# A change to a kernel

A Trainium2 kernel in raw Bass. Each change is traced through the code before it is run; then its result is given, and at the end why.

## The inputs

From the reference program:

~~~python
D_MODEL = 1024
BATCH = 1
SEQ = 512
DEPTH = 2
A_HEADS = 4
A_NOPE = 64
A_ROPE = 32
A_V = 64
Q_LORA = 192
KV_LORA = 128
ROPE_THETA = 10000.0
B_HEADS = 4
B_DIM = 64
DILATED_PATTERNS = ((128, 1), (512, 4), (2048, 16))
DIL_BLOCK = 128
C_HEADS = 4
C_DIM = 64
IDX_HEADS = 8
IDX_DIM = 32
IDX_TOPK_MAX = 256
D_HEADS = 4
D_QK = 32
D_V = 64
BRANCH_WIDTH = 256
MIX_WIDTH = 4 * BRANCH_WIDTH
NUM_BUCKETS = 32
MAX_DISTANCE = 2048
BIAS_HEADS = B_HEADS + C_HEADS + D_HEADS
Q_BLOCK = 128
NEG_INF = -1e30
EPS = 1e-6
SPLIT_SIZES = (
    Q_LORA, KV_LORA, A_ROPE, BRANCH_WIDTH,
    BRANCH_WIDTH, BRANCH_WIDTH, BRANCH_WIDTH, BRANCH_WIDTH,
    BRANCH_WIDTH, BRANCH_WIDTH, BRANCH_WIDTH, IDX_HEADS * IDX_DIM, IDX_DIM, IDX_HEADS, BRANCH_WIDTH,
    2 * D_HEADS * D_QK, 2 * D_HEADS * D_QK, D_HEADS * D_V, BRANCH_WIDTH,
)
IN_COLS = sum(SPLIT_SIZES)
kernel_name = "hybrid_mla_dilated_dsa_diff_parallel_heads"
_drawn_inputs = setup_inputs
def setup_inputs(seed: int = 0) -> dict:
    key = jax.random.key(seed)
    ks = jax.random.split(key, 12)
    nrm = jax.random.normal
    return {
        "x": nrm(ks[0], (BATCH, SEQ, D_MODEL), jnp.float32),
        "w_in": nrm(ks[1], (DEPTH, D_MODEL, IN_COLS), jnp.float32) * D_MODEL ** -0.5,
        "w_out": nrm(ks[2], (DEPTH, MIX_WIDTH, D_MODEL), jnp.float32) * MIX_WIDTH ** -0.5,
        "norm_pre": 1.0 + 0.05 * nrm(ks[3], (DEPTH, D_MODEL), jnp.float32),
        "norm_post": 1.0 + 0.05 * nrm(ks[4], (DEPTH, D_MODEL), jnp.float32),
        "mla_q_norm": 1.0 + 0.05 * nrm(ks[5], (DEPTH, Q_LORA), jnp.float32),
        "mla_kv_norm": 1.0 + 0.05 * nrm(ks[6], (DEPTH, KV_LORA), jnp.float32),
        "mla_w_uq": nrm(ks[7], (DEPTH, Q_LORA, A_HEADS * (A_NOPE + A_ROPE)), jnp.float32) * Q_LORA ** -0.5,
        "mla_w_ukv": nrm(ks[8], (DEPTH, KV_LORA, A_HEADS * (A_NOPE + A_V)), jnp.float32) * KV_LORA ** -0.5,
        "diff_lambda": 0.1 * nrm(ks[9], (DEPTH, 4, D_QK), jnp.float32),
        "diff_subln": 1.0 + 0.05 * nrm(ks[10], (DEPTH, D_V), jnp.float32),
        "rel_bias": 0.5 * nrm(ks[11], (NUM_BUCKETS, BIAS_HEADS), jnp.float32),
    }
def setup_inputs(seed=0):
    import zlib
    import numpy as np
    out = dict(_drawn_inputs(seed))
    spreads = {}
    factors = {'mla_q_norm': 3.823}
    for name, (base, spread) in spreads.items():
        noise = np.random.default_rng([zlib.crc32(name.encode()), seed]).standard_normal(out[name].shape)
        drawn = base * np.exp(spread * noise) if base else spread * noise
        out[name] = jnp.asarray(drawn.astype(out[name].dtype))
    for name, factor in factors.items():
        out[name] = (out[name] * factor).astype(out[name].dtype)
    return out
~~~

## The kernel

This version passes the check below. Parts that the changes do not touch are left out, as marked.

~~~python
from contextlib import ExitStack
import numpy as np
import concourse.bass as bass
from concourse import mybir
F32 = mybir.dt.float32
F32R = mybir.dt.float32r
ALU = mybir.AluOpType
ACT = mybir.ActivationFunctionType
AX_X = mybir.AxisListType.X
P = 128
DEPTH, SEQ, DM = 2, 512, 1024
NB = SEQ // P
KC = DM // P
HD = 64
HEADS = 4
A_QK, A_ROPE, QL, KVL = 96, 32, 192, 128
# ... lines 17 to 20 left out
EPS = 1e-6
# ... lines 22 to 52 left out
GO_W = DM // NGO
# ... lines 54 to 57 left out
SEL_BLOCKS = (3, 2, 1)
N_CONSTS = 12
TOPK_ROUNDS = 3 * TOPK // 8
BRANCHES = "DBCA"
# ... lines 62 to 71 stand in the diff
TOFF = [sum(P * (NB - k) for k in range(kb)) for kb in range(NB)]
HEAD_UNITS = [("u", 0), ("u", 1), ("unit", "cv", 0), ("u", 2), ("unit", "cv", 1), ("u", 3), ("unit", "cv", 2),
              ("unit", "cv", 3)]
FIRST_START = [("hmean", 0), ("hnorm", 0), ("u", 0), ("hmean", 1), ("half", 0), ("hnorm", 1), ("hmean", 2), ("u", 1),
               ("unit", "cv", 0), ("hnorm", 2), ("hmean", 3), ("half", 1), ("u", 2), ("unit", "cv", 1), ("hnorm", 3),
               ("half", 2), ("u", 3), ("unit", "cv", 2), ("half", 3), ("unit", "cv", 3)]
NEXT_START = [
# ... lines 79 to 81 left out
    [("u", 1), 3, ("hmean", 3), ("half", 0), ("unit", "cv", 0), ("half", 1), ("u", 2), ("hnorm", 3), ("unit", "cv", 1),
     ("half", 2), ("u", 3), ("unit", "cv", 2), ("half", 3), ("unit", "cv", 3)]
]
SCHEDULE = """
# ... lines 86 to 105 stand in the diff
    rounds = 0
    for words in SCHEDULE.replace("\n", ",").split(","):
        words = words.split()
        if not words:
            continue
        step = tuple(int(w) if w.isdigit() else w for w in words)
# ... lines 112 to 122 left out
        for tb in range(NB):
# ... lines 124 to 127 left out
SEQUENCE = sequence()
def units_of(step):
    k = step[0]
    if k == "u":
        return ["dve", "dve"]
    if k == "unit":
# ... lines 134 to 140 stand in the diff
    if k == "aup_head":
        return ["dve"]
    if k == "aup":
        return ["dve", "act"]
# ... lines 145 to 153 left out
UNIT_AT, UNIT_READER, UNIT_HIGH, UNIT_TURNED = {}, [], [], []
for _s in STEPS:
    UNIT_AT[_s] = len(UNIT_READER)
# ... lines 157 to 159 left out
NU = len(UNIT_READER)
def emptied(n, who):
    full, rest = divmod(n + 1, NU)
    return full * UNIT_READER.count(who) + UNIT_READER[:rest].count(who)
# ... lines 164 to 170 stand in the diff
NS_IDX = IDXH * (NB - 1)
NSJ = NB * sum(MAPS)
S_AT = [NB * sum(MAPS[:j]) for j in range(NJ + 1)]
NS = NS_IDX + NSJ
# ... lines 175 to 197 left out
    at = {("u", 2): [1], ("unit", "cv", 3): [2], ("y01",): [NGI + 3], ("y", 0): [NG]}
# ... lines 199 to 209 left out
def trunk(nc, x, w_in, w_out, norm_pre, norm_post, mla_q_norm, mla_kv_norm, mla_w_uq, mla_w_ukv,
# ... lines 211 to 217 left out
    with ExitStack() as ctx:
# ... lines 219 to 225 left out
        def at(name, room_name, shape, dt, skip=0):
            return nc.alloc_sbuf_tensor_at(name, shape, dt, offset=arena[room_name] + skip)
        KB = 1024
# ... lines 229 to 255 left out
        mix = at("mix", "uT", [P, 2, KC, SEQ], F32R)
        gate = at("gate", "gate", [P, KC, SEQ], F32)
        probs = [at(f"probs{i}", f"probs{i}", [P, PACK], F32) for i in range(4)]
        turned = [at(f"turned{i}", f"turned{i}", [P, PACK], F32) for i in range(2)]
# ... lines 260 to 267 left out
        staging = at("staging", "staging", [P, 2, 2, SEQ], F32R)
        tokq = [at(f"tokq{i}", "staging", [P, HEADS, A_QK], F32, skip=1536 * i) for i in range(2)]
        tokk = [at(f"tokk{i}", "staging", [P, HEADS, A_QK], F32, skip=3072 + 1536 * i) for i in range(2)]
        ropet = at("ropet", "staging", [P, HEADS, A_ROPE], F32, skip=6144)
# ... lines 272 to 282 stand in the diff
        mask = at("mask", "mask", [P, SEQ], F32)
        latq = at("latq", "latent", [P, 2, SEQ], F32)
        wuq = at("wuq", "wuq", [P, 2, HEADS * A_QK], F32)
        wukv = at("wukv", "wukv", [P, HEADS * P], F32)
# ... lines 287 to 298 left out
        wide = [at(f"wide{i}", "wide", [P, NB, 2, HD], F32, skip=2 * KB * i) for i in range(2)]
        tiny_at = [arena["small"]]
        def tiny(name, shape):
            n = (4 * int(np.prod(shape[1:])) + 31) // 32 * 32
            t = nc.alloc_sbuf_tensor_at(name, shape, F32, offset=tiny_at[0])
            tiny_at[0] += n
            assert tiny_at[0] <= top[0]
            return t
        ident = tiny("ident", [P, P])
# ... lines 308 to 310 left out
        best = tiny("best", [P, 8])
        negmax = tiny("negmax", [P, 4, 2, NB])
        sums = tiny("sums", [P, 4, 2, NB])
        inv = tiny("inv", [P, 4, 2, NB])
# ... lines 315 to 321 stand in the diff
        asum = tiny("asum", [P, 2, NB])
        lamdot = tiny("lamdot", [P, DEPTH, 2])
        neglam = tiny("neglam", [P, DEPTH])
        subln = tiny("subln", [P, DEPTH])
        gq = tiny("gq", [P, DEPTH, 2])
        gkv = tiny("gkv", [P, DEPTH])
        bank = ctx.enter_context(nc.psum_tensor("bank", [P, 8, 512], F32))
        WORK, SCORE, TURN, PV = 0, 2, 5, 7
        gspread = bank[:, TURN:TURN + 2, :].rearrange("p b c -> p (b c)")
        def unit_bank(n):
            l, i = divmod(n, NU)
            if UNIT_TURNED[i]:
                return SCORE + i % 2
            if i == NU - 1:
                return WORK + 1
            return WORK + (l * (NU - sum(UNIT_TURNED)) + i - sum(UNIT_TURNED[:i])) % 2
        def sem(name):
            return ctx.enter_context(nc.semaphore(name))
# ... lines 340 to 346 left out
        h_updated, h_stored = sem("h_updated"), sem("h_stored")
        gpre_loaded, gpost_loaded, a_loaded = sem("gpre_loaded"), sem("gpost_loaded"), sem("a_loaded")
        w_loaded = [sem(f"w_loaded{i}") for i in range(SLOTS)]
        w_high_done, w_low_done = sem("w_high_done"), sem("w_low_done")
        half_loaded, half_high, half_low = sem("half_loaded"), sem("half_high"), sem("half_low")
        grow_loaded, gspread_ready = sem("grow_loaded"), sem("gspread_ready")
        squares_summed, means_ready, roots_ready = sem("squares_summed"), sem("means_ready"), sem("roots_ready")
        u_ready = sem("u_ready")
        unit_ready, high_written = sem("unit_ready"), sem("high_written")
        emptied_by = {"act": sem("emptied_by_act"), "dve": sem("emptied_by_dve")}
        parts_stored = [sem(f"parts_stored{i}") for i in range(2)]
        stack_loaded = [sem(f"stack_loaded{i}") for i in range(len(STACKED))]
        scores_ready, relu_done, index_added = sem("scores_ready"), sem("relu_done"), sem("index_added")
        select_done, bias_ready = sem("select_done"), sem("bias_ready")
        shifted, exp_done, probs_ready = sem("shifted"), sem("exp_done"), sem("probs_ready")
        asum_stored, asum_loaded = sem("asum_stored"), sem("asum_loaded")
# ... lines 363 to 369 stand in the diff
        vector_step, lam_exp = sem("vector_step"), sem("lam_exp")
        out_stored = sem("out_stored")
        def wait_unit_emptied(eng, n):
            who = UNIT_READER[n % NU]
            eng.wait_ge(emptied_by[who], emptied(n, who))
        def wait_w_loaded(eng, g):
            eng.wait_ge(w_loaded[g % SLOTS], 16 * sum(len(GROUPS[i % NG][1]) if i % NG < NGI else 1
                                                      for i in range(g % SLOTS, g + 1, SLOTS)))
        def wait_w_used(eng, g):
            l, i = divmod(g, NG)
            if i < NGI:
                eng.wait_ge(unit_ready, l * NU + LAST_UNIT[i] + 1)
            else:
                eng.wait_ge(y_ready, y_count(l, i - NGI, NB - 1))
        def jobs_scored(l, j):
# ... lines 385 to 394 stand in the diff
        ctx.enter_context(nc.allow_non_contiguous_dma(reason="norm weights of a few hundred elements, turned"))
        block = ctx.enter_context(nc.Block())
        @block.sync
        def _(sp):
# ... lines 399 to 416 left out
            def spread(row, n):
# ... lines 418 to 543 left out
        def _(pool):
# ... lines 545 to 567 left out
            for l, step in SEQUENCE:
# ... lines 569 to 572 left out
                if step[0] == "fill":
# ... lines 574 to 579 left out
                    for q in range(1, NB):
                        ins = nc.gpsimd.tensor_tensor(buf[:, POFF[q]:POFF[q] + WID[q]],
# ... lines 582 to 585 left out
        def _(act):
# ... lines 587 to 622 left out
            for l, step in SEQUENCE:
# ... lines 624 to 628 left out
                if (l, step) in ((0, ("hnorm", 0)), (0, ("u", 0))):
                    half = int(kind == "u")
                    ks, w = slice(4 * half, 4 * half + 4), WIDTH[0]
                    act.wait_ge(w_loaded[0] if half else half_loaded, 16 * len(GROUPS[0][1]))
                    nc.scalar.activation(w_high[:, 0, ks, 0:w], w_raw[:, 0, ks, 0:w], ACT.Copy
                                         ).then_inc(w_high_done if half else half_high, 1)
# ... lines 635 to 638 left out
                if kind == "unit":
                    name, c = step[1:]
                    n = l * NU + UNIT_AT[step]
                    b = bank[:, unit_bank(n), :]
                    scale = {"qi": 1 / 16, "dq": DQK ** -0.5, "cqq": HD ** -0.5, "bq": HD ** -0.5}.get(name, 1.0)
                    if step[1:] in STACKED:
                        s = STACKED.index(step[1:])
# ... lines 646 to 652 stand in the diff
                        act.wait_ge(scores_ready, l * NS + NS_IDX + S_AT[4])
                    act.wait_ge(unit_ready, n + 1)
                    if name in ("cv", "dv", "bv"):
                        v = values[1] if name == "cv" else values[0]
                        if name == "cv":
                            nc.scalar.activation(wi[:, c, :], b[:, 256:264], ACT.Copy)
                        nc.scalar.activation(v[:, c, :], b[:, 0:256], ACT.Copy).then_inc(emptied_by["act"], 1)
                    elif step[1:] == ("cq", 0):
                        nc.scalar.activation(latq[:, 0, :], b, ACT.Copy).then_inc(emptied_by["act"], 1)
                    elif step[1:] == ("cq", 1):
                        nc.scalar.activation(latq[0:96, 1, :], b[0:96, :], ACT.Copy)
                        nc.scalar.activation(kidx[64:96, :], b[96:128, :], ACT.Copy)
                        nc.scalar.activation(kidx[0:32, :], b[96:128, :], ACT.Copy).then_inc(high_written, 1)
                    elif name == "ckv":
                        nc.scalar.activation(latkv[:], b, ACT.Copy).then_inc(emptied_by["act"], 1)
# ... lines 668 to 689 left out
                if kind == "scores":
                    j = step[1]
                    for i in range(step[2], step[3]):
# ... lines 693 to 695 left out
                        nc.scalar.activation(pr, pr, ACT.Exp, bias=negmax[:, j % 4, m, q:q + 1], scale=-1.0,
                                             accum_out=sums[:, j % 4, m, q:q + 1]).then_inc(exp_done, 1)
                if kind == "turn":
                    j, kb = step[1:]
                    jj = l * NJ + j
                    if kb == 0 and jj >= 2:
                        ll, before = divmod(jj - 2, NJ)
                        act.wait_ge(pv_ready, ll * NPV + PV_OF[before] + 1)
                    if kb == 0 and j == 0 and l > 0:
                        act.wait_ge(u_ready, (l + 1) * NB)
                    t = jj * NB + kb
                    w = P * (NB - kb)
# ... lines 708 to 723 stand in the diff
                    wait_unit_emptied(act, l * NU + UNIT_AT[("unit", "ckv", 0)])
                    nc.scalar.activation(sq[:, 0, :], latq[:, 0, :], ACT.Square)
                    nc.scalar.activation(sq[0:64, 1, :], latq[0:64, 1, :], ACT.Square)
                    nc.scalar.activation(sq[:, 2, :], latkv[:], ACT.Square).then_inc(lat_squared, 1)
                if kind == "asums":
                    n = l * NU + UNIT_AT[step]
                    act.wait_ge(unit_ready, n + 1)
                    nc.scalar.activation(arow[:], bank[:, unit_bank(n), :], ACT.Copy).then_inc(emptied_by["act"], 1)
                if kind == "aup":
# ... lines 733 to 735 left out
                    if tb == 0:
                        act.wait_ge(roots_ready, r + 1)
                        act.wait_ge(kr_ready, l + 1)
                        act.wait_ge(pv_ready, l * NPV + PV_OF[7] + 1)
# ... lines 740 to 772 left out
        def _(dve):
            steps = [0]
            def after(ins):
                steps[0] += 1
                ins.then_inc(vector_step, 1)
                dve.wait_ge(vector_step, steps[0])
# ... lines 779 to 786 left out
            def norm_h(l, tb):
                r = ROOT_AT[l, ("hmean", tb)]
                n = l * NU + UNIT_AT[("u", tb)]
                dve.wait_ge(roots_ready, r + 1)
# ... lines 791 to 795 left out
                if tb >= 2:
                    dve.wait_ge(unit_ready, l * NU + UNIT_AT[("u", tb - 2)] + 2)
# ... lines 798 to 800 left out
            def low_u(l, tb):
                for half in range(2):
                    n = l * NU + UNIT_AT[("u", tb)] + half
                    dve.wait_ge(high_written, highs(n))
# ... lines 805 to 810 stand in the diff
                after(nc.vector.tensor_tensor(lampr[:], pair[:, :, :, 0, :], pair[:, :, :, 1, :], ALU.mult))
                nc.vector.tensor_reduce(lamdot[:], lampr[:], AX_X, ALU.add).then_inc(lam_dots, 1)
            def lambdas():
                dve.wait_ge(lam_exp, 1)
# ... lines 815 to 824 left out
            def normalise(l, j):
                dve.wait_ge(exp_done, l * NSJ + S_AT[j + 1])
                bufs = probs_buffers(j)
                i = j % 4
                if MAPS[j] == 2:
# ... lines 830 to 835 stand in the diff
                                                             coef[:, i, q:q + 1], probs[bufs[0]][:, sl],
                                                             ALU.mult, ALU.add)
                    ins.then_inc(probs_ready, 1)
                else:
                    nc.vector.reciprocal(inv[:, i, 0], sums[:, i, 0]).then_inc(inv_ready, 1)
            for l, step in SEQUENCE:
# ... lines 842 to 848 left out
                if (l, step) in ((0, ("hnorm", 0)), (0, ("u", 0))):
                    half = int(kind == "u")
# ... lines 851 to 864 left out
                if kind == "unit" and UNIT_READER[UNIT_AT[step]] == "dve":
# ... lines 866 to 870 left out
                    if name == "cq":
                        ins = nc.vector.tensor_tensor(kidx[32:64, :], b[96:128, :], kidx[0:32, :].bitcast(F32),
                                                      ALU.subtract)
                    elif name[0] == "g":
                        k = 2 * "abcd".index(name[1]) + c
                        ins = nc.vector.scalar_tensor_tensor(gate[:, k, :], gate[:, k, :], 1.0, b, ALU.add, ALU.mult)
                    else:
# ... lines 878 to 883 left out
                        ins = nc.vector.scalar_tensor_tensor(lo, b, scale, hi.bitcast(F32), ALU.mult, ALU.subtract)
                    ins.then_inc(emptied_by["dve"], 1)
                if kind == "idx":
                    h = step[1]
                    for q in SEL_BLOCKS:
# ... lines 889 to 892 left out
                        before = mask[:, SEQ - WID[q]:SEQ] if h == 0 else row
# ... lines 894 to 907 left out
                if kind == "scores":
                    j = step[1]
                    br, h = JOBS[j]
# ... lines 911 to 914 left out
                    elif last_user(j) is not None:
                        dve.wait_ge(turn_ready, NB * (l * NJ + last_user(j) + 1))
# ... lines 917 to 925 left out
                                                       ).then_inc(shifted, 1)
                if kind == "norm":
                    normalise(l, step[1])
                if kind == "spread":
# ... lines 930 to 973 stand in the diff
                    dve.wait_ge(a_loaded, 48 * (l + 1))
                    nc.vector.tensor_scalar(wuq[:, 0, :], wuq[:, 0, :], gq[:, l, 0:1], A_QK ** -0.5, ALU.mult, ALU.mult)
                    nc.vector.tensor_scalar(wuq[0:QL - P, 1, :], wuq[0:QL - P, 1, :], gq[0:QL - P, l, 1:2],
                                            A_QK ** -0.5, ALU.mult, ALU.mult)
                    nc.vector.tensor_scalar(wukv[:], wukv[:], gkv[:, l:l + 1], None, ALU.mult).then_inc(a_folded, 1)
                    dve.wait_ge(asum_loaded, 32 * (l + 1))
                    after(nc.vector.tensor_scalar(means[:, r % 2, 0:4], asum[:, 0, :], 1.0 / QL, EPS, ALU.mult, ALU.add))
                    nc.vector.tensor_scalar(means[:, r % 2, 4:8], asum[:, 1, :], 1.0 / KVL, EPS, ALU.mult, ALU.add
                                            ).then_inc(means_ready, 1)
                    dve.wait_ge(unit_ready, n + 1)
# ... lines 984 to 991 left out
                if kind == "aup":
# ... lines 993 to 1009 left out
                    nc.vector.tensor_tensor(rot, rot, ropet[:], ALU.add).then_inc(tokq_ready, 1)
                if kind == "mix":
                    k = step[1]
                    dve.wait_ge(mix_high, l * KC + MIX_ORDER.index(k) + 1)
                    nc.vector.tensor_tensor(mix[:, 1, k, :], gate[:, k, :], mix[:, 0, k, :].bitcast(F32),
                                            ALU.subtract).then_inc(mix_low, 1)
                if kind == "y":
                    tb = step[1]
# ... lines 1018 to 1025 stand in the diff
                    r = ROOT_AT[l, ("y", tb)]
                    if tb == 0:
                        dve.wait_ge(gpost_loaded, 16 * (l + 1))
                    nc.vector.tensor_tensor(yg[:, tb, :], bank[:, 2 * tb:2 * tb + 2, :].rearrange("p b c -> p (b c)"),
                                            gpost[:], ALU.mult).then_inc(y_emptied, 1)
                    dve.wait_ge(roots_ready, r + 1)
                    dve.wait_ge(y_emptied, l * NB + tb + 1)
                    dve.wait_ge(h_loaded[tb], 16 * (l + 2))
                    nc.vector.scalar_tensor_tensor(hX[:, tb, :], yg[:, tb, :], roots[:, r, 0:1], hX[:, tb, :],
                                                   ALU.mult, ALU.add).then_inc(h_updated, 1)
        @block.tensor
        def _(pe):
            def work_bank(n):
                before = n - 1
# ... lines 1040 to 1044 left out
            def score_bank(l, i):
                n = l * NS + i
                if n >= 3:
                    ll, ii = divmod(n - 3, NS)
# ... lines 1049 to 1053 left out
            def turn_in(l, tb):
# ... lines 1055 to 1058 left out
                for half in range(2):
                    b = work_bank(n + half)
                    for k in range(4):
                        c = (4 * half + k) * P
                        ins = nc.tensor.transpose(b[:, k * P:(k + 1) * P], u[tb % 2][:, c:c + P], ident[:])
# ... lines 1064 to 1068 left out
            def output(l, c, tb, first=0, last=KC):
# ... lines 1070 to 1074 left out
                for i in range(first, last):
# ... lines 1076 to 1078 left out
                    ins = three(b, mix[:, 0, k, ts], mix[:, 1, k, ts], w_high[:, s, k, 0:GO_W],
# ... lines 1080 to 1084 left out
            for half in range(2):
                ins = nc.tensor.matmul(bank[:, TURN + half, :], ones_row[:], grow[:, 512 * half:512 * (half + 1)],
# ... lines 1087 to 1089 left out
            for l, step in SEQUENCE:
# ... lines 1091 to 1114 left out
                if kind == "unit":
# ... lines 1116 to 1124 left out
                    for k in range(4 if name == "cv" else 0, KC):
# ... lines 1126 to 1129 left out
                        else:
                            cs = slice(c * P, (c + 1) * P)
                            ins = three(b, w_high[:, s, k, cs], w_low[:, s, k, cs], uT[:, 0, k, :], uT[:, 1, k, :],
# ... lines 1133 to 1148 left out
                if kind == "scores":
                    j = step[1]
                    br, h = JOBS[j]
# ... lines 1152 to 1158 left out
                    for i in range(step[2], step[3]):
# ... lines 1160 to 1162 left out
                        if br == "D":
                            st = dqk[h // 2]
                            pair = 2 * (h % 2) + m
                            ins = nc.tensor.matmul(b, st[0:96, 0, pair, qs], st[0:96, 1, pair, ks],
                                                   start=True, stop=True)
                        elif br == "A":
                            ins = nc.tensor.matmul(b, aqk[0:A_QK, 0, h, qs], aqk[0:A_QK, 1, h, ks],
                                                   start=True, stop=True)
                        else:
                            qk = cqk if br == "C" else bqk
                            rows = slice(HD * (h % 2), HD * (h % 2) + HD)
                            ins = three(b, qk[rows, 0, 0, h // 2, qs], qk[rows, 0, 1, h // 2, qs],
                                        qk[rows, 1, 0, h // 2, ks], qk[rows, 1, 1, h // 2, ks], True, True)
                        ins.then_inc(scores_ready, 1)
                if kind == "turn":
                    j, kb = step[1:]
# ... lines 1179 to 1188 left out
                    for q in range(kb, NB):
                        if kb == 0 and JOBS[j][0] != "D":
                            pe.wait_ge(exp_done, l * NSJ + S_AT[j] + q + 1)
                        ins = nc.tensor.transpose(bank[:, TURN + t % 2, (q - kb) * P:(q - kb + 1) * P],
                                                  buf[:, POFF[q] + kb * P:POFF[q] + (kb + 1) * P], ident[:])
                    ins.then_inc(turn_ready, 1)
                if kind == "pv":
                    i = step[1]
                    j = PV_JOBS[i][0]
                    br, h = JOBS[j]
                    v = values[1] if br == "C" else values[0]
                    pe.wait_ge(turn_emptied, (l * NJ + PV_JOBS[i][-1] + 1) * NB)
                    if l * NPV + i > 0:
                        pe.wait_ge(pv_emptied, l * NPV + i)
                    if h == 0:
# ... lines 1204 to 1237 stand in the diff
                                                  wide[step[1] % 2][:, q].rearrange("p h d -> p (h d)"), ident[:])
                    ins.then_inc(unit_ready, 1)
                if kind == "asums":
                    n = l * NU + UNIT_AT[step]
                    pe.wait_ge(lat_squared, l + 1)
# ... lines 1243 to 1245 left out
                    nc.tensor.matmul(b[0:HD, :], ones[0:QL - P, :], sq[0:QL - P, 1, :], start=False, stop=True
                                     ).then_inc(unit_ready, 1)
                if kind == "aup_head":
# ... lines 1249 to 1251 left out
                    for tb in range(NB):
                        ins = nc.tensor.transpose(b[:, tb * A_ROPE:(tb + 1) * A_ROPE],
# ... lines 1254 to 1266 left out
                if kind == "aturn":
                    tb = step[1]
                    n = l * NU + UNIT_AT[step]
                    for i, tok in enumerate((tokq, tokk)):
# ... lines 1271 to 1275 left out
                        for h in range(HEADS):
                            ins = nc.tensor.transpose(b[0:A_QK, h * P:(h + 1) * P], tok[tb % 2][:, h, :], ident[:])
# ... lines 1278 to 1318 left out
    inv = (np.float32(10000.0) ** (-np.arange(0, A_ROPE, 2, dtype=np.float32) / np.float32(A_ROPE))).astype(np.float32)
# ... lines 1320 to 1338 left out
~~~

## The check

Each version is built for the chip and then run in the instruction-level simulator with its race detector on. The run must end, and the outputs must be finite and agree with the reference within bounds. A version can fail by a data race, a semaphore race, a deadlock, NaN or inf, wrong values, a read of memory that it has not written, or a refusal by the build. The simulator fills memory that was never written with NaN and refuses most reads of bytes that still belong to an earlier tile.

## Change 1, to the kernel above

~~~diff
--- before.py
+++ after.py
@@ -62,10 +62,10 @@
 JOBS = [(b, h) for b in BRANCHES for h in range(HEADS)]
 NJ = len(JOBS)
 MAPS = [2 if b == "D" else 1 for b, _ in JOBS]
-PV_JOBS = [(j,) for j in range(HEADS)] + [(j, j + 1) for j in range(HEADS, NJ, 2)]
+PV_JOBS = [(j, j + 1) for j in range(0, NJ, 2)]
 PV_OF = {j: i for i, jobs in enumerate(PV_JOBS) for j in jobs}
 NPV = len(PV_JOBS)
-NWIDE = NPV - HEADS
+NPD = HEADS // 2
 WID = [P * (q + 1) for q in range(NB)]
 POFF = [P * q * (q + 1) // 2 for q in range(NB)]
 PACK = POFF[-1] + WID[-1]
@@ -86,20 +86,20 @@
     unit cq 0, unit cq 1, unit qi 0, unit qi 1, unit dq 0, idx 0, unit dq 1, idx 1, unit dv 0, idx 2, unit dv 1, idx 3, unit dv 2, idx 4, unit dv 3, idx 5, unit dk 0, idx 6, idx 7, topk 1, unit dk 1, topk 3, unit gd 0
     scores 0 0 2, topk 4, unit gd 1, scores 0 2 5, topk 2, unit gb 0, scores 0 5 7, scores 0 7 8, norm 0, unit gb 1, turn 0 0
     scores 1 0 1, scores 1 1 4, topk 2, turn 0 1, unit ckv 0, topk 1, scores 1 4 7, turn 0 2, turn 0 3, scores 1 7 8, topk 2
-    scores 2 0 2, norm 1, unit bq 0, scores 2 2 3, topk 1, unit bq 1, turn 1 0, turn 1 1, scores 2 3 6, pv 0, scores 2 6 8, norm 2, turn 1 2, turn 1 3, unit bk 0, turn 2 0, turn 2 1
-    scores 3 0 1, scores 3 1 4, turn 2 2, topk 4, unit bk 1, scores 3 4 6, pv 1, scores 3 6 8, turn 2 3, dsquares 0, norm 3, dscale 0, squares_a
-    scores 4 0 3, unit cqq 0, turn 3 0, dnorm 0, scores 4 3 4, topk 5, turn 3 1, pv 2, unit cqq 1, turn 3 2
-    scores 5 0 2, turn 3 3, topk 1, unit ck 0, turn 4 0, norm 4, turn 4 1, topk 1, scores 5 2 4, topk 1, turn 4 2, turn 4 3, topk 1, pv 3, topk 1, topk 1, topk 1, unit ck 1, topk 1
-    scores 6 0 1, unit bv 0, topk 1, unit bv 1, unit bv 2, norm 5, dsquares 1, scores 6 1 4, dscale 1, topk 1, turn 5 0, turn 5 1, asums, topk 1, topk 2, unit bv 3, topk 1, topk 1, topk 1, wide 4, dnorm 1
-    scores 7 0 3, topk 1, topk 2, turn 5 2, fill 8, norm 6, turn 5 3, topk 1, unit gc 0, fill 9, topk 3, scores 7 3 4, unit gc 1, norm 7, turn 6 0, fill 10, spread 4, fill 11, pv 4, turn 6 1, turn 6 2
-    scores 8 0 2, turn 6 3, turn 7 0, scores 8 2 4, wide 5, turn 7 1, unit ga 0, aload, turn 7 2, turn 7 3, spread 5, pv 5
+    scores 2 0 2, norm 1, unit bq 0, scores 2 2 3, topk 1, unit bq 1, turn 1 0, turn 1 1, scores 2 3 6, turn 1 2, turn 1 3, scores 2 6 8, norm 2, pv 0, unit bk 0, turn 2 0, turn 2 1, dsum 0
+    scores 3 0 1, scores 3 1 4, turn 2 2, topk 4, unit bk 1, scores 3 4 6, scores 3 6 8, turn 2 3, wide 0, norm 3, squares_a
+    scores 4 0 3, unit cqq 0, turn 3 0, spread 0, scores 4 3 4, topk 5, turn 3 1, unit cqq 1, turn 3 2
+    scores 5 0 2, turn 3 3, topk 1, pv 1, unit ck 0, turn 4 0, norm 4, turn 4 1, topk 1, scores 5 2 4, topk 1, dsum 1, turn 4 2, turn 4 3, topk 1, topk 1, topk 1, wide 1, topk 1, unit ck 1, topk 1
+    scores 6 0 1, unit bv 0, topk 1, unit bv 1, unit bv 2, norm 5, spread 1, scores 6 1 4, topk 1, turn 5 0, turn 5 1, asums, topk 1, topk 2, unit bv 3, topk 1, topk 1, topk 1, wide 2
+    scores 7 0 3, topk 1, topk 2, turn 5 2, fill 8, norm 6, turn 5 3, topk 1, unit gc 0, fill 9, topk 3, scores 7 3 4, unit gc 1, norm 7, turn 6 0, fill 10, spread 2, fill 11, pv 2, turn 6 1, turn 6 2
+    scores 8 0 2, turn 6 3, turn 7 0, scores 8 2 4, wide 3, turn 7 1, unit ga 0, aload, turn 7 2, turn 7 3, spread 3, pv 3
     scores 9 0 1, turn 8 0, turn 8 1, norm 8, aup_head, unit ga 1, mix 6, turn 8 2, scores 9 1 4, aup 0, turn 8 3, aup 1, turn 9 0, norm 9
-    scores 10 0 1, turn 9 1, aturn 0, wide 6, scores 10 1 4, aup 2
-    scores 11 0 1, turn 9 2, scores 11 1 4, norm 10, spread 6, turn 9 3, aturn 1, pv 6, aup 3, turn 10 0, aturn 2, turn 10 1, turn 10 2, mix 7, norm 11, turn 10 3, aturn 3, turn 11 0, turn 11 1, wide 7
+    scores 10 0 1, turn 9 1, aturn 0, wide 4, scores 10 1 4, aup 2
+    scores 11 0 1, turn 9 2, scores 11 1 4, norm 10, spread 4, turn 9 3, aturn 1, pv 4, aup 3, turn 10 0, aturn 2, turn 10 1, turn 10 2, mix 7, norm 11, turn 10 3, aturn 3, turn 11 0, turn 11 1, wide 5
     scores 12 0 2, scores 12 2 4
-    scores 13 0 2, spread 7, turn 11 2, turn 11 3, scores 13 2 4, norm 12, mix 3, pv 7, mix 2, turn 12 0, turn 12 1, turn 12 2, norm 13, turn 12 3, turn 13 0
-    scores 14 0 2, turn 13 1, wide 8, turn 13 2, scores 14 2 4
-    scores 15 0 1, norm 14, mix 4, mix 5, turn 13 3, scores 15 1 4, spread 8, norm 15, turn 14 0, pv 8, ya 0, wide 9, turn 14 1, turn 14 2, turn 14 3, turn 15 0, turn 15 1, spread 9, turn 15 2, turn 15 3, ya 2, pv 9, mix 0, mix 1, ya 1
+    scores 13 0 2, spread 5, turn 11 2, turn 11 3, scores 13 2 4, norm 12, mix 3, pv 5, mix 2, turn 12 0, turn 12 1, turn 12 2, norm 13, turn 12 3, turn 13 0
+    scores 14 0 2, turn 13 1, wide 6, turn 13 2, scores 14 2 4
+    scores 15 0 1, norm 14, mix 4, mix 5, turn 13 3, scores 15 1 4, spread 6, norm 15, turn 14 0, pv 6, ya 0, wide 7, turn 14 1, turn 14 2, turn 14 3, turn 15 0, turn 15 1, spread 7, turn 15 2, turn 15 3, ya 2, pv 7, mix 0, mix 1, ya 1
 """
 def layer_steps():
     st = list(HEAD_UNITS)
@@ -134,7 +134,7 @@
         if step[1] in ("cv", "dv", "bv", "ckv"):
             return ["act"]
         return ["act"] if step[1:] == ("cq", 0) else ["dve"]
-    if k in ("dnorm", "spread"):
+    if k in ("dsum", "spread"):
         return ["dve"]
     if k == "asums":
         return ["act"]
@@ -164,7 +164,7 @@
 def highs(n):
     full, rest = divmod(n + 1, NU)
     return full * UNIT_HIGH.count(True) + UNIT_HIGH[:rest].count(True)
-ROOTS = [(l, s) for l, s in SEQUENCE if s[0] in ("hmean", "dsquares", "aup_head", "y")]
+ROOTS = [(l, s) for l, s in SEQUENCE if s[0] in ("hmean", "dsum", "aup_head", "y")]
 ROOT_AT = {r: i for i, r in enumerate(ROOTS)}
 def y_count(l, c, tb):
     return l * NGO * NB + (c * NB + tb + 1 if c < 2 else 2 * NB + 2 * tb + c - 1)
@@ -272,11 +272,10 @@
         kr = at("kr", "staging", [P, NB, A_ROPE], F32, skip=6656)
         kr2 = at("kr2", "staging", [P, NB, A_ROPE], F32, skip=7168)
         krx = at("krx", "staging", [P, NB, A_ROPE], F32, skip=7680)
-        odsq = at("odsq", "staging", [P, NB, 2, HD], F32)
+        dsq = at("dsq", "staging", [P, SEQ], F32)
         sq = at("sq", "sq", [P, 3, SEQ], F32)
         arow = at("arow", "sq", [P, SEQ], F32)
         ones = at("ones", "sq", [P, HD], F32, skip=6 * KB)
-        od = at("od", "staging", [P, NB, 2, HD], F32, skip=2 * KB)
         select = at("select", "select", [P, PACK - P], F32)
         kidx = at("kidx", "kidx", [P, SEQ], F32R)
         strips = at("strips", "strips", [P, HEADS, SEQ], F32)
@@ -315,7 +314,9 @@
         coef = tiny("coef", [P, 4, NB])
         sumsq = tiny("sumsq", [P, NB])
         ysq = tiny("ysq", [P, NB, 2])
-        dsum = tiny("dsum", [P, 2 * NB])
+        desq = tiny("desq", [P, HEADS, NB])
+        ysum = tiny("ysum", [P, 1])
+        pairs = tiny("pairs", [P, 2])
         means = tiny("means", [P, 2, 8])
         roots = tiny("roots", [P, len(ROOTS), 8])
         minus_half = tiny("minus_half", [P, 8])
@@ -363,7 +364,7 @@
         inv_ready, wide_ready = sem("inv_ready"), sem("wide_ready")
         turn_ready, turn_emptied = sem("turn_ready"), sem("turn_emptied")
         pv_ready, pv_emptied = sem("pv_ready"), sem("pv_emptied")
-        od_ready, a_folded, lat_squared = sem("od_ready"), sem("a_folded"), sem("lat_squared")
+        d_squared, a_folded, lat_squared = sem("d_squared"), sem("a_folded"), sem("lat_squared")
         tokq_ready, kr_ready = sem("tokq_ready"), sem("kr_ready")
         mix_high, mix_low = sem("mix_high"), sem("mix_low")
         y_ready, y_squared, y_emptied = sem("y_ready"), sem("y_squared"), sem("y_emptied")
@@ -385,10 +386,10 @@
             return l * NSJ + S_AT[j + 1]
         def gate_of(i):
             br, h = JOBS[PV_JOBS[i][0]]
-            return 2 * "ABC".index(br) + h // 2
+            return 2 * "ABCD".index(br) + h // 2
         def wait_gated(eng, l, k):
             if k >= 6:
-                eng.wait_ge(emptied_by["dve"], emptied(l * NU + UNIT_AT[("dnorm", k - 6)], "dve"))
+                wait_unit_emptied(eng, l * NU + UNIT_AT[("spread", k - 6)])
             else:
                 j = {2: 5, 3: 7, 4: 9, 5: 11, 0: 13, 1: 15}[k]
                 eng.wait_ge(pv_emptied, l * NPV + PV_OF[j] + 1)
@@ -646,7 +647,7 @@
                         if s >= 2:
                             act.wait_ge(parts_stored[s % 2], 16 * (3 * l + s // 2))
                     if name in ("bv",):
-                        act.wait_ge(pv_ready, l * NPV + HEADS)
+                        act.wait_ge(pv_ready, l * NPV + NPD)
                     if name in ("bq", "bk"):
                         act.wait_ge(scores_ready, l * NS + NS_IDX + S_AT[2])
                     if name in ("cqq", "ck"):
@@ -708,16 +709,30 @@
                     act.wait_ge(turn_ready, t + 1)
                     nc.scalar.activation(turned[j % 2][:, TOFF[kb]:TOFF[kb] + w], bank[:, TURN + t % 2, 0:w],
                                          ACT.Copy).then_inc(turn_emptied, 1)
+                if kind == "pv" and step[1] < NPD:
+                    i = step[1]
+                    if l * NPD + i > 0:
+                        ll, before = divmod(l * NPD + i - 1, NPD)
+                        act.wait_ge(unit_ready, ll * NU + UNIT_AT[("dsum", before)] + 1)
+                    act.wait_ge(pv_ready, l * NPV + i + 1)
+                    nc.scalar.activation(dsq[:], bank[:, PV, :], ACT.Square).then_inc(d_squared, 1)
                 if kind == "wide":
                     i = step[1]
                     j = PV_JOBS[i][0]
-                    act.wait_ge(inv_ready, l * (NJ - HEADS) + j - HEADS + 2)
-                    if l * NWIDE + i - HEADS >= 2:
-                        ll, before = divmod(l * NWIDE + i - HEADS - 2, NWIDE)
-                        act.wait_ge(unit_ready, ll * NU + UNIT_AT[("spread", before + HEADS)] + 1)
-                    nc.scalar.activation(wide[i % 2][:].rearrange("p q h d -> p h q d"),
-                                         inv[:, j % 4:j % 4 + 2, 0, :].unsqueeze(3).to_broadcast([P, 2, NB, HD]),
-                                         ACT.Copy).then_inc(wide_ready, 1)
+                    if l * NPV + i >= 2:
+                        ll, before = divmod(l * NPV + i - 2, NPV)
+                        act.wait_ge(unit_ready, ll * NU + UNIT_AT[("spread", before)] + 1)
+                    if i < NPD:
+                        r = ROOT_AT[l, ("dsum", i)]
+                        act.wait_ge(roots_ready, r + 1)
+                        nc.scalar.activation(wide[i % 2][:].rearrange("p q h d -> p (q h) d"),
+                                             roots[:, r, :].unsqueeze(2).to_broadcast([P, 2 * NB, HD]),
+                                             ACT.Copy).then_inc(wide_ready, 1)
+                    else:
+                        act.wait_ge(inv_ready, l * (NJ - HEADS) + j - HEADS + 2)
+                        nc.scalar.activation(wide[i % 2][:].rearrange("p q h d -> p h q d"),
+                                             inv[:, j % 4:j % 4 + 2, 0, :].unsqueeze(3).to_broadcast([P, 2, NB, HD]),
+                                             ACT.Copy).then_inc(wide_ready, 1)
                 if kind == "squares_a":
                     if l > 0:
                         act.wait_ge(asum_stored, 32 * l)
@@ -805,6 +820,9 @@
                     ks, ts = slice(4 * half, 4 * half + 4), slice(tb * P, (tb + 1) * P)
                     nc.vector.tensor_tensor(uT[:, 1, ks, ts], bank[:, unit_bank(n), :].rearrange("p (k t) -> p k t", k=4),
                                             uT[:, 0, ks, ts].bitcast(F32), ALU.subtract).then_inc(emptied_by["dve"], 1)
+            for half in range(2):
+                for h in range(2):
+                    nc.vector.memset(pairs[HD * half:HD * (half + 1), h:h + 1], float(h == half))
             after(nc.vector.memset(means[:], 1.0))
             def lambda_dots():
                 pair = lamin[:].rearrange("p l (e t) d -> p l e t d", t=2)
@@ -830,6 +848,8 @@
                     after(nc.vector.reciprocal(inv[:, i], sums[:, i]))
                     after(nc.vector.scalar_tensor_tensor(coef[:, i], inv[:, i, 1], neglam[:, l:l + 1], sums[:, i, 0],
                                                          ALU.mult, ALU.mult))
+                    nc.vector.scalar_tensor_tensor(desq[:, j, :], sums[:, i, 0], EPS, sums[:, i, 0],
+                                                   ALU.mult, ALU.mult)
                     for q in range(NB):
                         sl = slice(POFF[q], POFF[q] + WID[q])
                         ins = nc.vector.scalar_tensor_tensor(probs[bufs[0]][:, sl], probs[bufs[1]][:, sl],
@@ -930,44 +950,33 @@
                     n = l * NU + UNIT_AT[step]
                     k = gate_of(step[1])
                     wait_unit_emptied(dve, l * NU + UNIT_AT[("unit", "g" + "abcd"[k // 2], k % 2)])
+                    if step[1] < NPD:
+                        dve.wait_ge(pv_emptied, l * NPV + step[1] + 1)
                     dve.wait_ge(unit_ready, n + 1)
                     nc.vector.tensor_tensor(gate[:, k, :], bank[:, unit_bank(n), :], gate[:, k, :], ALU.mult
                                             ).then_inc(emptied_by["dve"], 1)
                 if kind == "pv":
-                    j = PV_JOBS[step[1]][0]
-                    br, h = JOBS[j]
-                    dve.wait_ge(pv_ready, l * NPV + step[1] + 1)
-                    if br == "D":
-                        if h % 2 == 0 and (h > 0 or l > 0):
-                            dve.wait_ge(unit_ready, (l if h else l - 1) * NU + UNIT_AT[("dnorm", 0 if h else 1)] + 1)
-                        nc.vector.tensor_tensor(od[:, :, h % 2, :],
-                                                bank[:, PV, 0:NB * HD].rearrange("p (t d) -> p t d", d=HD),
-                                                inv[:, j % 4, 0, :].unsqueeze(2).to_broadcast([P, NB, HD]),
-                                                ALU.mult).then_inc(pv_emptied, 1)
+                    k = gate_of(step[1])
+                    if step[1] < NPD:
+                        wait_unit_emptied(dve, l * NU + UNIT_AT[("unit", "gd", k % 2)])
+                        dve.wait_ge(d_squared, l * NPD + step[1] + 1)
+                        nc.vector.scalar_tensor_tensor(gate[:, k, :], bank[:, PV, :], subln[:, l:l + 1],
+                                                       gate[:, k, :], ALU.mult, ALU.mult).then_inc(pv_emptied, 1)
                     else:
-                        k = gate_of(step[1])
+                        dve.wait_ge(pv_ready, l * NPV + step[1] + 1)
                         wait_unit_emptied(dve, l * NU + UNIT_AT[("spread", step[1])])
                         nc.vector.scalar_tensor_tensor(gate[:, k, :], bank[:, PV, :], 0.5, gate[:, k, :],
                                                        ALU.mult, ALU.mult).then_inc(pv_emptied, 1)
-                if kind == "dsquares":
+                if kind == "dsum":
+                    i = step[1]
+                    n = l * NU + UNIT_AT[step]
                     r = ROOT_AT[l, step]
-                    dve.wait_ge(pv_emptied, l * NPV + 2 * step[1] + 2)
-                    after(nc.vector.tensor_tensor(odsq[:], od[:], od[:], ALU.mult))
-                    after(nc.vector.tensor_reduce(dsum[:].rearrange("p (t h) -> p t h", h=2), odsq[:], AX_X, ALU.add))
-                    nc.vector.tensor_scalar(means[:, r % 2, :], dsum[:], 1.0 / HD, EPS, ALU.mult, ALU.add
-                                            ).then_inc(means_ready, 1)
-                if kind == "dscale":
-                    r = ROOT_AT[l, ("dsquares", step[1])]
-                    dve.wait_ge(roots_ready, r + 1)
-                    nc.vector.tensor_tensor(od[:], od[:],
-                                            roots[:, r, :].rearrange("p (t h) -> p t h", h=2).unsqueeze(3)
-                                            .to_broadcast([P, NB, 2, HD]), ALU.mult).then_inc(od_ready, 1)
-                if kind == "dnorm":
-                    n = l * NU + UNIT_AT[step]
-                    k = 6 + step[1]
                     dve.wait_ge(unit_ready, n + 1)
-                    nc.vector.scalar_tensor_tensor(gate[:, k, :], bank[:, unit_bank(n), :], subln[:, l:l + 1],
-                                                   gate[:, k, :], ALU.mult, ALU.mult).then_inc(emptied_by["dve"], 1)
+                    nc.vector.scalar_tensor_tensor(means[:, r % 2, :].rearrange("p (t h) -> p t h", h=2),
+                                                   bank[:, unit_bank(n), 0:2 * NB].rearrange("p (t h) -> p t h", h=2),
+                                                   1.0 / HD, desq[:, 2 * i:2 * i + 2, :].rearrange("p h t -> p t h"),
+                                                   ALU.mult, ALU.add).then_inc(means_ready, 1)
+                    nc.vector.tensor_copy(ysum[:], bank[:, unit_bank(n), 0:1]).then_inc(emptied_by["dve"], 1)
                 if kind == "aup_head":
                     n = l * NU + UNIT_AT[step]
                     r = ROOT_AT[l, ("aup_head",)]
@@ -1018,8 +1027,8 @@
                     r = ROOT_AT[l, step]
                     dve.wait_ge(y_squared, (l + 1) * NB + l * NB + tb + 1)
                     dve.wait_ge(roots_ready, r - 1)
-                    after(nc.vector.tensor_tensor(dsum[:, 0:1], ysq[:, tb, 0:1], ysq[:, tb, 1:2], ALU.add))
-                    nc.vector.tensor_scalar(means[:, r % 2, 0:1], dsum[:, 0:1], 1.0 / DM, EPS,
+                    after(nc.vector.tensor_tensor(ysum[:], ysq[:, tb, 0:1], ysq[:, tb, 1:2], ALU.add))
+                    nc.vector.tensor_scalar(means[:, r % 2, 0:1], ysum[:], 1.0 / DM, EPS,
                                             ALU.mult, ALU.add).then_inc(means_ready, 1)
                 if kind == "hupdate":
                     tb = step[1]
@@ -1204,34 +1213,25 @@
                         ready = {"D": ("unit", "dv", NB - 1), "C": ("unit", "cv", NB - 1),
                                  "B": ("unit", "bv", NB - 1), "A": ("aup", NB - 1)}[br]
                         wait_unit_emptied(pe, l * NU + UNIT_AT[ready] + int(br == "A"))
-                    if br == "D":
-                        hs = slice(HD * h, HD * (h + 1))
-                        tr = turned[j % 2]
-                        for q in range(NB):
-                            for kb in range(q + 1):
-                                a = TOFF[kb] + (q - kb) * P
-                                ins = nc.tensor.matmul(bank[:, PV, HD * q:HD * (q + 1)], tr[:, a:a + P], v[:, kb, hs],
-                                                       start=kb == 0, stop=kb == q)
-                    else:
-                        for kb in range(NB):
-                            for half in range(2):
-                                hs = slice(HD * (h + half), HD * (h + half + 1))
-                                tr = turned[(j + half) % 2]
-                                ins = nc.tensor.matmul(bank[HD * half:HD * (half + 1), PV, kb * P:SEQ], v[:, kb, hs],
-                                                       tr[:, TOFF[kb]:TOFF[kb] + P * (NB - kb)],
-                                                       start=kb == 0, stop=kb == NB - 1)
+                    for kb in range(NB):
+                        for half in range(2):
+                            hs = slice(HD * (h + half), HD * (h + half + 1))
+                            tr = turned[(j + half) % 2]
+                            ins = nc.tensor.matmul(bank[HD * half:HD * (half + 1), PV, kb * P:SEQ], v[:, kb, hs],
+                                                   tr[:, TOFF[kb]:TOFF[kb] + P * (NB - kb)],
+                                                   start=kb == 0, stop=kb == NB - 1)
                     ins.then_inc(pv_ready, 1)
-                if kind == "dnorm":
-                    n = l * NU + UNIT_AT[step]
-                    pe.wait_ge(od_ready, 2 * l + step[1] + 1)
+                if kind == "dsum":
+                    n = l * NU + UNIT_AT[step]
+                    pe.wait_ge(d_squared, l * NPD + step[1] + 1)
                     b = work_bank(n)
-                    for tb in range(NB):
-                        ins = nc.tensor.transpose(b[:, tb * P:(tb + 1) * P],
-                                                  od[:, tb].rearrange("p h d -> p (h d)"), ident[:])
+                    for q in range(NB):
+                        ins = nc.tensor.matmul(b[:, 2 * q:2 * q + 2], dsq[:, q * P:(q + 1) * P], pairs[:],
+                                               start=True, stop=True)
                     ins.then_inc(unit_ready, 1)
                 if kind == "spread":
                     n = l * NU + UNIT_AT[step]
-                    pe.wait_ge(wide_ready, l * NWIDE + step[1] - HEADS + 1)
+                    pe.wait_ge(wide_ready, l * NPV + step[1] + 1)
                     b = work_bank(n)
                     for q in range(NB):
                         ins = nc.tensor.transpose(b[:, q * P:(q + 1) * P],
~~~

### Trace

1. Hunks in order.
- `PV_JOBS` becomes 8 pairs, `NPV` = 8, `NPD` = 2.
- `SCHEDULE`: `dsquares`, `dscale`, `dnorm` leave; `dsum 0/1`, `wide 0/1`, `spread 0/1` enter; pv, wide and spread are renumbered.
- `units_of`, `ROOTS`: `dsum` replaces `dnorm` and `dsquares`.
- `odsq` and `od` go; `dsq` [P, 512] sits at offset 0 of `staging`.
- `tiny`: `dsum` goes; `desq`, `ysum`, `pairs` come.
- `od_ready` becomes `d_squared`; `gate_of`, `wait_gated` and the `bv` wait are adjusted.
- ScalarE: new Square of `bank[:, PV, :]` into `dsq`; `wide` gains a `roots` branch.
- VectorE: `pairs` memsets, `desq` in `normalise`, new `pv` D branch, `dsum`, `ysum`.
- TensorE: one `pv` form for all branches, `dsum` matmuls, new `wide_ready` count.

2. Units. Before: `dnorm 0/1` plus `spread 4..9`, 8 units. After: `dsum 0/1` plus `spread 0..7`, 10 units. All are read by "dve". The new `dsum` step increments `emptied_by["dve"]` once, on the `tensor_copy`, and each `spread` once, so `emptied` matches. `UNIT_TURNED` and the body of `work_bank` are left out.

3. PV bank 7. For l = 0, i = 0: TensorE increments `pv_ready` to 1. ScalarE waits `pv_ready >= 1`, squares, and `d_squared` becomes 1. VectorE waits `d_squared >= 1` and then reads the bank. Can both engines read bank 7 together? The Trainium skill, page "PSUM — Partial Sum Buffer", counts read against read as a collision; `dve.wait_ge(d_squared, l * NPD + step[1] + 1)` separates them. `pv 1` waits `pv_emptied >= 1`, which follows both reads. At l = 1, i = 1 the values are `pv_ready >= 10` and `d_squared >= 4`, both exact.

4. The pv matmuls. Halves write partitions 0-63 and 64-127, different quadrants, each with `start=kb == 0` over columns 0:512. At kb = 3 columns 384:512 accumulate onto bits set at kb = 0. For `pv 1`, h = 2 gives `hs` 128:192 and 192:256, inside the 256 columns of `v`.

5. `turned` buffers. `turn j 0` on ScalarE waits `pv_ready >= PV_OF[j-2] + 1`: j = 2, 3 need `pv 0`; j = 4, 5 need `pv 1`. The schedule has `pv 0` after `turn 1 3` and before `turn 2 0`, and `pv 1` after `turn 3 3` and before `turn 4 0`. `pv 0` waits `turn_emptied >= 8`, `pv 1` waits 16. No cycle forms. The `bv` wait `pv_ready >= l*8 + 2` is `pv 1`, which precedes `unit bv 0`.

6. `dsq` between ScalarE and TensorE. `dsum i` waits `d_squared`. The next Square waits `unit_ready` for the earlier `dsum` unit: for l = 1, i = 0, `divmod(1, 2)` gives layer 0, `dsum 1`. Correct. The four matmuls write columns 2q:2q+2, each `start=True, stop=True`; a later start clears bits only, and nothing accumulates, so earlier columns stand. Output is [token, head], matching `"p (t h) -> p t h"`.

7. `dsq` against `staging`. `dsq` covers bytes 0 to 2047 per partition, the same bytes as `staging[:, 0, 0, :]`. ScalarE fills `staging` at the `STACKED` units under `if s >= 2: act.wait_ge(parts_stored[s % 2], ...)`, and DMAs carry it out. Do those units overlap the life of `dsq`? The new wait before the Square has no `parts_stored` term. The removed VectorE writes to `od` and `odsq` had none printed either; they waited on `pv_ready` and `pv_emptied`. The stacked list is left out, as are the staging writes. The printed constant `3 * l + s // 2` implies three stores per buffer per layer, six stacked units: `qi 0/1`, `dq 0/1`, `dk 0/1` fit, and D scores read a stacked `dqk`. All six precede `scores 0`, while `bq`, `bk`, `cqq`, `ck` are read through `three(...)` unstacked. `pv 0` follows scores of jobs 0 to 2, which consumed both q and k stacks, so the stores are upstream of `pv_ready`. `tokq[0]` shares the bytes but is written at `aup 0` on VectorE, which has already waited `unit_ready` for `dsum 1`.

8. `pairs`. Four memsets cover partitions 0-63 and 64-127, both columns. They carry no increment of their own; `after(nc.vector.memset(means[:], 1.0))` follows on the same in-order queue and waits for its completion. TensorE reads `pairs` behind `d_squared`, which descends from `probs_ready` set by VectorE much later.

9. `desq`. It reads `sums[:, i, 0]` after `exp_done` and writes `desq[:, j, :]`, j = 0..3, without an increment. The following instructions write `probs` and do not read it; the last one increments `probs_ready`. `dsum 0` reads j = 0, 1 behind `unit_ready`, which descends from turns that need those probabilities; the D turn wait is left out. `sums` slot 0 is rewritten at `scores 4`, whose exps wait on VectorE work issued after `norm 0`.

10. Arithmetic. The probabilities are p0 + coef·p1, which is s0 times the normalised difference. Then mean(raw²) + EPS·s0² = s0²·(mean(o²) + EPS), and raw times its inverse root equals the normalised o. `subln[:, l:l + 1]` is applied per partition as `dnorm` did, on the same (h d) layout. The values agree.

11. `means` slots. Before, the write to `means[:, r % 2]` came in `dsquares`; now in `dsum`. `dsum 1` (slot of the last `hmean`, r − 2) and `aup_head` (slot of `dsum 0`) overwrite slots whose roots VectorE has seen: `hnorm 3` waits directly, and `spread 0` follows `wide 0`, which waits `roots_ready`. The producer of `roots` is left out.

12. `wide` and `gate`. `wide_ready` rises once per wide step in order 0..7, and TensorE waits `l*8 + i + 1`. `wide 2` waits `spread 0`, `wide 3` waits `spread 1`; both precede them in the schedule. For i = 2, j = 4, `inv_ready >= 2` is `norm 5`, earlier. On `gate[:, 6]` the order is `gd 0` emptied, `pv 0`, then `spread 0` behind `pv_emptied >= 1`; `mix 6` waits for `spread 0` emptied.

13. `ysum`. The `dsum` copy has one PSUM input, written by the q = 0 matmul. Two writes per layer plus the `y` write are each separated by waits that descend from `emptied_by["dve"]`; the next `y` write follows a read with a `roots_ready` wait between. The two `dsum` instructions only read the bank, on one engine, and the second increments.

14. Space. `tiny` grows by 64 + 32 + 32 − 32 = 96 bytes; `top[0]` is left out.

15. Weighing. No printed line yields a fault. The riskiest new access is the Square reading bank 7 and writing `dsq` in `staging`: the bank is closed by the `d_squared` wait, the reuse by the `unit_ready` wait on the earlier `dsum`, and the staging stores by their position upstream of `pv_ready`. The version should pass, with a race on `staging` as the residual risk.

Verdict before the run: it passes the check (chance of passing: 69 in 100).

### Result

The version passed the check. It also gave the right result on a Trainium2 chip.

## Why change 1 passed

A near version failed with a data race:

~~~text
PsumBankConflict: PSUM bank conflict (core 0): Activation READ(bank) and the earlier DVE READ(bank) both use PSUM bank 7, partitions 0-31, and nothing orders them: the earlier instruction is DVE instruction #171 and engine Activation is only synchronized with DVE instructions through #163.
[cut]
~~~

From that version to this one:

~~~diff
--- before.py
+++ after.py
@@ -960,5 +960,5 @@
                     if step[1] < NPD:
                         wait_unit_emptied(dve, l * NU + UNIT_AT[("unit", "gd", k % 2)])
-                        dve.wait_ge(pv_ready, l * NPV + step[1] + 1)
+                        dve.wait_ge(d_squared, l * NPD + step[1] + 1)
                         nc.vector.scalar_tensor_tensor(gate[:, k, :], bank[:, PV, :], subln[:, l:l + 1],
                                                        gate[:, k, :], ALU.mult, ALU.mult).then_inc(pv_emptied, 1)
@@ -1210,8 +1210,4 @@
                     if l * NPV + i > 0:
                         pe.wait_ge(pv_emptied, l * NPV + i)
-                    if i == 0 and l > 0:
-                        pe.wait_ge(d_squared, l * NPD)
-                    if 0 < i <= NPD:
-                        pe.wait_ge(d_squared, l * NPD + i)
                     if h == 0:
                         ready = {"D": ("unit", "dv", NB - 1), "C": ("unit", "cv", NB - 1),
~~~

The change gives PSUM bank 7 two readers after each D `pv` step: ScalarE's `nc.scalar.activation(dsq[:], bank[:, PV, :], ACT.Square)` and VectorE's `scalar_tensor_tensor` into `gate[:, k, :]`. The Trainium skill, page "PSUM — Partial Sum Buffer", states the deciding rule: two engines on one bank and quadrant at once collide, read against read included, with an error status and mostly wrong data.

The line that keeps it right is `dve.wait_ge(d_squared, l * NPD + step[1] + 1)`. The Square increments `d_squared` on completion, at values 1, 2 in layer 0 and 3, 4 in layer 1, so VectorE reads only afterwards.

The near version had `dve.wait_ge(pv_ready, l * NPV + step[1] + 1)` there. Both engines were released by the same TensorE increment, with nothing between them. Its message names an Activation read and a DVE read of bank 7, partitions 0-31, unordered; these are likely the Square and the `gate` update. Message and skill page agree.

The same wait also puts `pv_emptied` behind both reads, so `pe.wait_ge(pv_emptied, l * NPV + i)` holds the next matmuls off the bank until the Square is done.

The trace in hindsight. The forecast was right. Step 3 decided it: it raised the read-against-read collision on bank 7 and closed it with the `d_squared` wait; its values 10 and 4 for l = 1, i = 1 recount correctly.

Step 7 guessed the members of `STACKED` from `3 * l + s // 2`. Steps 2, 9, 11 and 14 rested on left-out lines: `work_bank`, the D turn wait, the producer of `roots`, `top[0]`. The pass settles these as far as the build and race detector go: no race on `staging` was reported and `tiny` fits. The chip run confirms the values of step 10.

To carry over. When a change adds a second engine reading a PSUM bank in the same quadrant, check that one reader waits on the other's completion; both waiting on the matmul's semaphore leaves them unordered, and two reads of one bank and quadrant collide.
